# A change to a kernel

A Trainium2 kernel in raw Bass. Each change is traced through the code before it is run; then its result is given, and at the end why.

## The inputs

From the reference program:

~~~python
D_MODEL = 2048
BATCH = 1
SEQ = 256
DEPTH = 1
DEC_BATCH = 8
DEC_SEQ = 4
PAST_LEN = 1024
PAGE_SIZE = 128
GLA_HEADS = 4
GLA_DK = D_MODEL // 16
GLA_DV = D_MODEL // 8
GLA_GATE_RANK = 16
GLA_TAU = 16.0
GLA_CHUNK = 32
FOX_HEADS = 8
FOX_DH = D_MODEL // 16
Q_BLOCK = 128
N_GROUPS = 4
EXPERTS_PER_GROUP = 4
N_EXPERTS = N_GROUPS * EXPERTS_PER_GROUP
TOP_K_IN_GROUP = 2
D_EXPERT = D_MODEL // 4
RMS_EPS = 1e-6
GLA_KW = GLA_HEADS * GLA_DK
GLA_VW = GLA_HEADS * GLA_DV
FOX_W = FOX_HEADS * FOX_DH
IN_SPLIT = (GLA_KW, GLA_KW, GLA_VW, GLA_VW, GLA_GATE_RANK, FOX_W, FOX_W, FOX_W, FOX_HEADS, D_MODEL, D_MODEL)
D_IN = sum(IN_SPLIT)
kernel_name = 'hybrid_gla_fox_hmoe_step'
~~~

The reference program's inputs, by name, type and shape:

~~~text
x_prompt: float32 [1, 256, 2048]
x_sample: float32 [8, 4, 2048]
cache_k: float32 [1, 80, 128, 8, 128]
cache_v: float32 [1, 80, 128, 8, 128]
cache_logf: float32 [1, 80, 128, 8]
state_gla: float32 [1, 8, 4, 128, 256]
page_table: int32 [8, 8]
c_prompt: float32 [1, 2048]
c_sample: float32 [8, 2048]
w_ada: float32 [1, 2048, 12288]
b_ada: float32 [1, 12288]
g_norm1: float32 [1, 2048]
g_norm2: float32 [1, 2048]
g_final: float32 [2048]
w_in: float32 [1, 2048, 10264]
w_a2: float32 [1, 16, 512]
b_a: float32 [1, 512]
b_f: float32 [1, 8]
g_gla_norm: float32 [1, 256]
w_up_a: float32 [1, 1024, 2048]
w_up_b: float32 [1, 1024, 2048]
w_out: float32 [1, 2048, 2048]
w_grp: float32 [1, 2048, 4]
b_grp: float32 [1, 4]
w_exp: float32 [1, 2048, 16]
b_exp: float32 [1, 16]
w_gate_e: float32 [1, 16, 2048, 512]
w_up_e: float32 [1, 16, 2048, 512]
w_down_e: float32 [1, 16, 512, 2048]
~~~

## The kernel

This version passes the check below. Parts that the changes do not touch are left out, as marked.

~~~python
from contextlib import ExitStack
import concourse.bass as bass
from concourse import mybir
ALU = mybir.AluOpType
ACT = mybir.ActivationFunctionType
AX = mybir.AxisListType
F32 = mybir.dt.float32
I32 = mybir.dt.int32
P = 128
D = 2048
KT = D // P
TP = 256
DB, DT = 8, 4
TS = DB * DT
T = TP + TS
NC = 1 + DB
H_A, DV = 4, 256
VB = DV // P
H_B = 8
PAST, PAGE = 1024, 128
NPG = PAST // PAGE
NG, EG = 4, 4
NE = NG * EG
FE = D // 4
TT = 96
NT = T // TT
W = 64
NWIN = NE + (2 * T - NE) // W + 2
NROW = 2 * T + W
EPS = 1e-6
SCALE = float(P) ** -0.5
BIG = 1e30
N_SMALL = 10
SLOTS = 6
SLOT = 4096
COL_QB = 2 * 512 + 2 * 1024 + 16
COL_LRA = COL_QB - 16
COL_FB = COL_QB + 3 * 1024
COL_GA = COL_FB + 8
COL_GB = COL_GA + D
LEVELS = (64, 32, 16, 8, 4, 2, 1)
STEPS = {
# ... lines 43 to 56 left out
def ds(i, n):
    return bass.ds(i, n)
def build(nc, io, out):
    with ExitStack() as ctx:
        made = {}
        def sem(name):
            if name not in made:
                made[name] = ctx.enter_context(nc.semaphore(name))
            return made[name]
        reached = {name: 0 for name in STEPS}
        def step(name):
            for engine, names in STEPS.items():
                if name in names:
                    return sem(engine), names.index(name) + 1
        def reach(name):
            s, n = step(name)
            engine = [e for e, names in STEPS.items() if name in names][0]
            assert n == reached[engine] + 1, name
            reached[engine] = n
            return s
        def sb(name, shape, dt=F32):
            return ctx.enter_context(nc.sbuf_tensor(name, shape, dt))
# ... lines 79 to 101 left out
        h_rows = nc.dram_tensor("h_rows", [T, D], F32).ap()
        x_kept = nc.dram_tensor("x_kept", [P, KT * T], F32).ap()
        gates_kept = nc.dram_tensor("gates_kept", [P, 2 * KT * T], F32).ap()
        entries = nc.dram_tensor("entries", [W * NWIN, 4], F32).ap()
        r_rows = nc.dram_tensor("r_rows", [DB * H_B * NPG, PAGE], F32).ap()
        y_rows = nc.dram_tensor("y_rows", [2 * NROW, D // 2], F32).ap()
        ps = ctx.enter_context(nc.psum_tensor("ps", [P, 8, 512], F32))
        def slot(s):
            return ring[:, (s % SLOTS) * SLOT:(s % SLOTS + 1) * SLOT]
        def ztile(i, n=1):
            return z[:, i * T:(i + n) * T].rearrange("p (n t) -> p n t", t=T)
        qa, ka, va, ra = ztile(0, 4), ztile(4, 4), ztile(8, 8), ztile(16, 8)
        qb, kb, vb = ztile(24, 8), ztile(32, 8), ztile(40, 8)
# ... lines 115 to 122 left out
        xflat = xT[:, :, :].rearrange("p k t -> p (k t)")
# ... lines 124 to 129 left out
        wk = ring[:, 4 * SLOT:6 * SLOT]
# ... lines 131 to 135 left out
        def level_pair(n):
            return buf3[2 * (n % 2)], buf3[2 * (n % 2) + 1]
# ... lines 138 to 152 left out
        def state_of(b):
            first, _, o = states[(0, 0, 0, 0, 1, 1, 2, 2)[b]]
            return o[:, (b - first) * 1024:(b - first + 1) * 1024].rearrange("p (h v) -> p h v", h=H_A)
# ... lines 156 to 159 left out
        w3 = z[:, 8 * T:24 * T]
# ... lines 161 to 164 left out
        st_p = w3[:, 3640:3640 + 16]
        kbS = work2[0:TS, 0:1024]
        vbS = work2[0:TS, 1024:2048]
        ktR = wk[:, 0:8 * 512].rearrange("p (n t) -> p n t", n=8)
        pS = wk[:, 4096:4096 + 2 * 1056].rearrange("p (g n) -> p g n", g=2)
        r_rep = z[:, 32 * T:32 * T + 2 * PAST].rearrange("p (g n) -> p g n", g=2)
        pE = z[:, 32 * T + 2 * PAST:32 * T + 2 * PAST + 2 * 1056].rearrange("p (g n) -> p g n", g=2)
        pTS = w3[:, 1280:3328].rearrange("p (g n t) -> p g n t", g=2, n=8)
        pTN = w3[0:TS, 3328:3584].rearrange("p (g t) -> p g t", g=2)
        o_all = w3[:, 4300:4556].rearrange("p (g t) -> p g t", g=2)
# ... lines 175 to 180 left out
        after = rstd[:, 0:P]
        st_s = w3[:, 200:232]
        hflat = hT[:, :, :].rearrange("p k t -> p (k t)")
        def sig(g):
            return hflat[:, g % 2 * 8 * T:(g % 2 + 1) * 8 * T]
# ... lines 186 to 188 left out
        before = z[0:TT, 13600:13600 + TT]
# ... lines 190 to 217 left out
        ADA, WIN, UP, WOUT = 2, 18, 42, 50
        MOE = WOUT + 8
        EXTRA = DB
        LATER = 8
        def place(n):
            later = LATER if n >= UP and n % SLOTS < 2 else 0
            return n // SLOTS - (1 if n % SLOTS < 2 else 0) + later
        def freed(n):
            return place(n) + 1 + (EXTRA if n >= UP and n % SLOTS < 4 else 0)
        def freed_for_pages(s):
            return place(UP + s) + 1
        def filled(n):
            return 16 * (place(n) + 1)
        def used(n, turn):
            return sem(f"ring_free{n % SLOTS}"), turn + (freed(n) + 1)
        def later_place(m):
            return place(UP + m % 2) - LATER + m // 2
        def key_bank(n):
            return 5 if n == 15 else 4 + n % 3
        def key_bank_copied(n):
            before_n = [m for m in range(n - 16, n) if key_bank(m % 16) == key_bank(n)][-1]
            return before_n % 2, 8 + before_n // 2 + 1
        block = ctx.enter_context(nc.Block())
        @block.sync
        def _(sp):
            sp.dma_start(c_in[0:1, :], io["c_prompt"]).then_inc(sem("c_loaded"), 16)
            sp.dma_start(c_in[1:NC, :], io["c_sample"]).then_inc(sem("c_loaded"), 16)
            def load(dst, src):
                sp.dma_start(dst, src).then_inc(sem("small_loaded"), 16)
# ... lines 247 to 273 left out
            def store_gate(j):
                sp.wait_ge(sem("gate_copied"), j + 1)
                sp.dma_start(gates_kept[:, j * T:(j + 1) * T], stage[j % 3]).then_inc(sem(f"gate_kept{j % 3}"), 16)
# ... lines 277 to 286 left out
            def gates_back(g):
                for part in range(2):
                    sp.dma_start(sig(g)[:, part * 4 * T:(part + 1) * 4 * T],
                                 gates_kept[:, (part * KT + 4 * g) * T:(part * KT + 4 * g + 4) * T]).then_inc(sem(f"gates_back{g % 2}"), 16)
            def pages(b, s):
                name = ("cache_k", "cache_v")[s // 2]
                for n in range(4):
                    pg = sp.value_load(ptab[0:1, ds(b * NPG + (s % 2 * 4 + n), 1)], min_val=0, max_val=io["cache_k"].shape[1] - 1)
                    if n == 0:
                        if s == 2:
                            sp.wait_ge(*step("gla_scratch_free"))
                        sp.wait_ge(sem(f"ring_free{s}"), b + freed_for_pages(s))
                    sp.dma_start(slot(s)[:, n * 1024:(n + 1) * 1024],
                                 io[name][0, ds(pg, 1)].rearrange("a p h d -> (a p) (h d)")).then_inc(sem(f"kv_full{s}"), 16)
            pages(0, 0)
            pages(0, 1)
# ... lines 303 to 305 left out
            gates_back(1)
            with sp.Fori(0, DB - 1) as b:
                pages(b + 1, 0)
                pages(b, 2)
                pages(b, 3)
                pages(b + 1, 1)
            pages(DB - 1, 2)
            pages(DB - 1, 3)
            for n in range(8):
                if n == 4:
                    sp.wait_ge(*step("work_free"))
                if n == 6:
                    sp.wait_ge(sem("merged"), 1 + 4)
                    gates_back(2)
                sp.wait_ge(sem(f"ring_free{(UP + n) % SLOTS}"), freed(UP + n))
                src = io[("w_up_a", "w_up_b")[n % 2]][0, :, n // 2 * 512:(n // 2 + 1) * 512]
                sp.dma_start(slot(UP + n).rearrange("p (k n) -> p k n", k=8),
                             src.rearrange("(k p) n -> p k n", p=P)).then_inc(sem(f"ring_full{(UP + n) % SLOTS}"), 16)
            sp.wait_ge(sem("merged"), 1 + 8)
            gates_back(3)
            for n in range(8):
                j, q = n // 2, n % 2
                sp.wait_ge(sem(f"ring_free{(WOUT + n) % SLOTS}"), freed(WOUT + n))
                src = io["w_out"][0, q * 8 * P:(q + 1) * 8 * P, j * 512:(j + 1) * 512]
                sp.dma_start(slot(WOUT + n).rearrange("p (k n) -> p k n", k=8),
                             src.rearrange("(k p) n -> p k n", p=P)).then_inc(sem(f"ring_full{(WOUT + n) % SLOTS}"), 16)
            def expert(e, turn):
                for n in range(6):
                    s = (MOE + n) % SLOTS
                    sp.wait_ge(sem(f"ring_free{s}"), turn + freed(MOE + n))
                    if n < 4:
                        src = io[("w_gate_e", "w_up_e")[n % 2]][0, ds(e, 1)].rearrange("a (p k) n -> p (a k n)", p=P)[:, n // 2 * SLOT:(n // 2 + 1) * SLOT]
                    else:
                        src = io["w_down_e"][0, ds(e, 1)].rearrange("a (p k) n -> p (a k n)", p=P)[:, (n - 4) * SLOT:(n - 3) * SLOT]
                    sp.dma_start(slot(s), src).then_inc(sem(f"ring_full{s}"), 16)
# ... lines 341 to 366 left out
        def _(pool):
# ... lines 368 to 399 left out
            pool.dma_start(x_kept, xflat).then_inc(sem("x_kept"), 16)
# ... lines 401 to 403 left out
            pool.wait_ge(sem("x_kept"), 16)
# ... lines 405 to 441 left out
            for first, n, o in states:
                pool.dma_start(out["gla_sample"][0, first:first + n].rearrange("b h k v -> k b h v"),
                               o.rearrange("p (b h v) -> p b h v", b=n, h=H_A)).then_inc(sem("state_stored"), 16)
            pool.wait_ge(*step("ra_sig"))
            pool.tensor_tensor(sig8, ra, sig8, ALU.mult).then_inc(sem("gate_a_ready"), 1)
# ... lines 447 to 459 left out
            pool.tensor_tensor(oaT, oaT, sig8, ALU.mult)
            pool.drain()
            pool.sem_inc(sem("oa_final"), 1)
            pool.wait_ge(sem("state_stored"), 48)
            pool.dma_start(xflat, x_kept).then_inc(sem("x_back"), 16)
            pool.wait_ge(*step("s_new_copied"))
            r_heads = r_rows.rearrange("(m n) k -> m (n k)", n=NPG)
            for g in range(2):
                for j in range(DT):
                    pool.dma_start(r_rep[j:P:DT, g, :], r_heads[32 * g:32 * g + 32, :]).then_inc(sem(f"r_rep_full{g}"), 16)
            pool.wait_ge(*step("ob_ready"))
            pool.iota(iota_pos[:, :], pattern=[[1, T]], base=0, channel_multiplier=0, allow_small_or_imprecise_dtypes=True)
            pool.affine_select(out=before, in_=ones[0:TT, 0:TT], compare_op=ALU.is_gt, fill=0.0, base=0,
                               pattern=[[1, TT]], channel_multiplier=-1)
            for s in range(4):
# ... lines 475 to 488 left out
            for c in range(NT):
                for s in range(2):
                    pool.indirect_dma_start(entries, bass.IndirectOffsetOnAxis(ap=pos_i[:, 2 * c + s:2 * c + s + 1], axis=0),
                                            entry[:, c, s, :], None).then_inc(sem("entries_put"), 16)
            def gather(w):
                pool.tensor_copy(take, listed_i[0:W, ds(2 * w, 1)])
                pool.drain()
                pool.indirect_dma_start(hg, None, h_rows, bass.IndirectOffsetOnAxis(ap=take, axis=0)).then_inc(sem("hg_full"), 16)
# ... lines 497 to 513 left out
            pool.wait_ge(sem("state_stored"), 48)
            pool.wait_ge(sem("kv_stored"), 6 * 16)
        @block.tensor
        def _(pe):
            def mm(o, lhsT, rhs, start, stop, free=False):
                return nc.tensor.matmul(o, lhsT, rhs, start=start, stop=stop, skip_group_check=free)
            def release(name, count, *slots):
                pe.wait_ge(sem(name), count)
                for s in slots:
                    pe.sem_inc(sem(f"ring_free{s % SLOTS}"), 1)
            def tr(o, i):
                n = i.shape[0]
                return nc.tensor.transpose(o, i, ident[0:n, 0:n])
# ... lines 527 to 548 left out
            def turn(section, row, bank):
                pe.wait_ge(sem("mod_row_ready"), section + 1)
                for jt in range(4):
                    last = tr(ps[:, bank, jt * P:(jt + 1) * P], mod_row[:, row, jt * P:(jt + 1) * P])
                last.then_inc(sem("mod_turned"), 1)
# ... lines 554 to 760 left out
            for i in range(H_B + 1):
# ... lines 762 to 775 left out
                if i >= 1:
# ... lines 777 to 792 left out
                    last.then_inc(sem("fox_pv"), 1)
            pe.wait_ge(sem("fox_out"), H_B)
            for g in range(2):
                for c in range(4):
# ... lines 797 to 800 left out
            last.then_inc(reach("s_new_ready"), 1)
            pe.wait_ge(*step("s_new_copied"))
            pe.wait_ge(sem("gate_copied"), 32)
            def turn_keys(b, r):
                g, half = r % 2, r // 2
                if g == 0:
                    pe.wait_ge(sem(f"kv_full{half}"), b * 64 + 64)
                for c in range(4):
                    n = 4 * r + c
                    e, count = key_bank_copied(n)
                    pe.wait_ge(sem(f"kt_copied{e}"), b * 8 + count)
                    w = slot(half)
                    for pgi in range(4):
                        last = tr(ps[:, key_bank(n), pgi * PAGE:(pgi + 1) * PAGE],
                                  w[:, pgi * 1024 + (4 * g + c) * P:pgi * 1024 + (4 * g + c + 1) * P])
                    last.then_inc(sem("kt_turned_s"), 1)
                if g == 1:
                    release("kt_turned_s", b * 16 + 4 * (r + 1), half)
            def score(b, r):
                g, half = r % 2, r // 2
                pe.wait_ge(sem("kt_copied0"), b * 8 + (8 + 2 * (r + 1)))
                pe.wait_ge(sem("kt_copied1"), b * 8 + (8 + 2 * (r + 1)))
                for c in range(4):
                    last = mm(ps[32 * c:32 * c + 32, 2 * g + half, :], qb[:, 4 * g + c, TP:T], ktR[:, 4 * (r % 2) + c, :], True, True)
                last.then_inc(sem("s_scored"), 1)
            def sample_sequence(b, more):
                score(b, 0)
                turn_keys(b, 2)
                score(b, 1)
                turn_keys(b, 3)
                score(b, 2)
                score(b, 3)
                if more:
                    turn_keys(b + 1, 0)
                    turn_keys(b + 1, 1)
                pe.wait_ge(sem("o_all_ready"), b + 1)
                for g in range(2):
                    pe.wait_ge(sem("s_prob"), b * 2 + (g + 1))
                    for q in range(2):
                        for n in range(4):
                            last = tr(ps[:, 2 * g + q, n * P:(n + 1) * P], pE[:, g, (4 * q + n) * P:(4 * q + n + 1) * P])
                        last.then_inc(sem("pt_turned"), 1)
                pe.wait_ge(sem("kt_copied0"), b * 8 + (20 if more else 15))
                for g in range(2):
                    last = tr(ps[0:TS, 4, g * P:(g + 1) * P], pE[:, g, PAST:PAST + TS])
                last.then_inc(sem("pt_turned"), 1)
                for s in (2, 3):
                    pe.wait_ge(sem(f"kv_full{s}"), b * 64 + 64)
                for g in range(2):
                    pe.wait_ge(sem("pt_copied0"), b * 3 + (1 + 2 * g))
                    pe.wait_ge(sem("pt_copied1"), b * 2 + (g + 1))
                    for n in range(NPG):
                        for c in range(4):
                            h = 4 * g + c
                            v = slot(2 + n // 4)[:, (n % 4) * 1024 + h * P:(n % 4) * 1024 + (h + 1) * P]
                            mm(ps[32 * c:32 * c + 32, 7, g * P:(g + 1) * P], pTS[:, g, n, 32 * c:32 * c + 32], v, n == 0, False)
                    if g == 0:
                        pe.wait_ge(sem("pt_copied0"), b * 3 + 3)
                        pe.sem_inc(sem("pt_seen"), 1)
                    for c in range(4):
                        h = 4 * g + c
                        last = mm(ps[32 * c:32 * c + 32, 7, g * P:(g + 1) * P], pTN[:, g, 32 * c:32 * c + 32],
                                  vbS[:, h * P:(h + 1) * P], False, True)
                last.then_inc(sem("o_b_ready"), 1)
                release("o_b_ready", b + 1, 2, 3)
            turn_keys(0, 0)
            turn_keys(0, 1)
            with pe.Fori(0, DB - 1) as b:
                sample_sequence(b, True)
            sample_sequence(DB - 1, False)
            pe.wait_ge(sem("o_all_ready"), DB + 1)
            for g in range(2):
                last = tr(ps[:, 0, g * P:(g + 1) * P], o_all[:, g, :])
# ... lines 874 to 876 left out
            for n in range(32):
# ... lines 878 to 886 left out
                if t == 3:
                    release("up_tile", n + 1, at)
            pe.wait_ge(sem("merged"), 17)
            for n in range(KT):
                j, t = n // 4, n % 4
# ... lines 892 to 962 left out
            def turn_rows():
                for k in range(KT):
                    last = tr(ps[:, 1 + k // 8, (k % 8) * W:(k % 8 + 1) * W], hg.rearrange("t (p k) -> t k p", k=KT)[:, k, :])
                last.then_inc(sem("hs_turned"), 1)
# ... lines 967 to 1005 left out
        def _(act):
            def f(o, i, func, **kw):
                return nc.scalar.activation(o, i, func, **kw)
# ... lines 1009 to 1024 left out
            def win_round(i):
                for n in range(1, 12, 2):
                    act.wait_ge(sem("win_tile"), i * 12 + (n + 1))
                    f(z[:, ds(i * (12 * T) + n * T, T)], ps[:, n % 6, 0:T], ACT.Copy).then_inc(sem("win_bank_free1"), 1)
                    if n == 11:
                        act.wait_ge(sem("mod_summed"), i + 3)
                        act.wait_ge(sem("mod_turned"), i + 2)
                        f(mod_row[:, 2, :], ps[:, 7, :], ACT.Copy).then_inc(sem("mod_row_ready"), 1)
# ... lines 1033 to 1036 left out
            def keep_gates(*tiles):
                for j in tiles:
                    act.wait_ge(sem("gate_tile"), j + 1)
                    if j >= 3:
                        act.wait_ge(sem(f"gate_kept{j % 3}"), 16 * (j // 3))
                    f(stage[j % 3], ps[:, 7 - j % 2, 0:T], ACT.Copy).then_inc(sem("gate_copied"), 1)
# ... lines 1043 to 1083 left out
                             accum_out=st_p[:, 8 + 4 * (h % 2) + q:8 + 4 * (h % 2) + q + 1])
                last.then_inc(sem("fox_exp"), 1)
                keep_gates(*((), (26,), (27,), (), (28,), (29,), (30,), (31,))[h])
            def copy_keys(b, used, *batches):
                for n in batches:
                    act.wait_ge(sem("kt_turned_s"), b * 16 + (n + 1))
                    if used is not None:
                        act.wait_ge(sem("s_scored"), used)
                    f(ktR[:, 4 * (n // 4 % 2) + n % 4, :], ps[:, key_bank(n), :], ACT.Copy).then_inc(sem("kt_copied1"), 1)
            def sample_sequence(b, more):
                copy_keys(b, b * 4 + 1, 9, 11)
                copy_keys(b, b * 4 + 2, 13, 15)
                for g in range(2):
                    act.wait_ge(sem("s_max"), b * 2 + (g + 1))
                    f(pE[:, g, :], pS[:, g, :], ACT.Exp, scale=-1.0, bias=st_s[:, 4 * g:4 * g + 1],
                      accum_out=st_s[:, 24 + g:25 + g]).then_inc(sem("s_prob"), 1)
                    if more and g == 0:
                        copy_keys(b + 1, b * 4 + 3, 1)
                if more:
                    copy_keys(b + 1, b * 4 + 3, 3)
                    copy_keys(b + 1, b * 4 + 4, 5, 7)
                for g in range(2):
                    act.wait_ge(sem("pt_turned"), b * 5 + (2 * g + 2))
                    f(pTS[:, g, 4:8, :], ps[:, 2 * g + 1, :].rearrange("p (n t) -> p n t", n=4), ACT.Copy).then_inc(sem("pt_copied1"), 1)
            act.wait_ge(sem("oa_final"), 1)
            copy_keys(0, None, 1, 3, 5, 7)
            with act.Fori(0, DB - 1) as b:
                sample_sequence(b, True)
            sample_sequence(DB - 1, False)
            for g in range(4):
                act.wait_ge(sem(f"gates_back{g % 2}"), 32 * (g // 2 + 1))
                f(sig(g), sig(g), ACT.Sigmoid).then_inc(sem("gate_sig"), 1)
            act.wait_ge(sem("merged"), 17)
            act.dma_start(wrt[:, :, 0:4], io["w_grp"][0].rearrange("(k p) n -> p k n", p=P)).then_inc(sem("router_loaded"), 16)
            act.dma_start(wrt[:, :, 4:20], io["w_exp"][0].rearrange("(k p) n -> p k n", p=P)).then_inc(sem("router_loaded"), 16)
# ... lines 1119 to 1123 left out
            for k in range(KT):
                act.wait_ge(sem("h2_scaled"), k + 1)
                f(hT[:, k, 0:TP], hT[:, k, 0:TP], ACT.Identity, bias=modT[:, 48 + k, 0:1]).then_inc(sem("h2_shifted"), 1)
            for n in range(12):
                act.wait_ge(sem("htok_turned"), n + 1)
                f(hTok[:, n // 4, (n % 4) * 512:(n % 4 + 1) * 512], ps[0:TT, 2 + n % 4, :], ACT.Copy).then_inc(sem("htok_copied"), 1)
            act.wait_ge(sem("rt_shifted"), 1)
            f(rt[:, 400:412], rt[:, 400:412], ACT.Exp).then_inc(sem("rt_exp"), 1)
            act.wait_ge(sem("rt_shifted"), 2)
            f(rt[:, 420:423], rt[:, 420:423], ACT.Exp).then_inc(sem("rt_exp"), 1)
# ... lines 1134 to 1141 left out
            def copy_rows(n):
                act.wait_ge(sem("hs_turned"), n)
                for a in range(2):
                    last = f(hs[:, 8 * a:8 * a + 8, :], ps[:, 1 + a, :].rearrange("p (k t) -> p k t", t=W), ACT.Copy)
                last.then_inc(sem("hs_ready"), 1)
# ... lines 1147 to 1155 left out
            for c in range(3):
                n = P if c < 2 else TS
                act.wait_ge(sem("x3_ready"), c + 1)
                f(y_b[0:n, c, :], y_a[0:n, c, :], ACT.Square, accum_out=tok_ss[0:n, c:c + 1]).then_inc(sem("x3_squared"), 1)
                act.wait_ge(sem("x3_squared"), c + 1)
                f(tok_rs[0:n, c:c + 1], tok_ss[0:n, c:c + 1], ACT.Sqrt, scale=1.0 / D, bias=eps_col[0:n]).then_inc(sem("x3_root"), 1)
        @block.vector
        def _(v):
            def tt(o, a, b, op):
                return nc.vector.tensor_tensor(o, a, b, op)
            def tsc(o, a, s1, s2, op0, op1=None):
                return nc.vector.tensor_scalar(o, a, s1, s2, op0) if op1 is None else nc.vector.tensor_scalar(o, a, s1, s2, op0, op1)
            def stt(o, a, s, b, op0, op1):
                return nc.vector.scalar_tensor_tensor(out=o, in0=a, scalar=s, in1=b, op0=op0, op1=op1)
            def copy(o, a):
                return nc.vector.tensor_copy(o, a)
            for name, n in (("late_free0", 1), ("late_free1", 1), ("win_bank_free0", 3), ("win_bank_free1", 3),
                            ("up_bank_free", 8), ("gate_up_read", 1),
                            ("merged", 1), ("o_all_ready", 1), ("kt_copied0", 8), ("kt_copied1", 8),
                            *((f"ring_free{s}", 1) for s in range(SLOTS)),
                            ("y_bank_free", 1), ("y_out_free", 1)):
                v.sem_inc(sem(name), n)
# ... lines 1178 to 1193 left out
            def add_bias(section, bank):
                v.wait_ge(sem("mod_turned"), section + 1)
                at = section * KT
                at = slice(at, at + KT) if isinstance(section, int) else ds(at, KT)
                o = modT[:, at, :].rearrange("p (c t) n -> p t c n", c=4)
                s = ps[:, bank, :].rearrange("p (t c n) -> p t c n", t=4, c=4)[:, :, :, 0:NC]
                bias = vcol[:, at].rearrange("p (c t) -> p t c", c=4).unsqueeze(3).to_broadcast([P, 4, 4, NC])
                tt(o, s, bias, ALU.add).then_inc(sem("mod_ready"), 1)
# ... lines 1202 to 1220 left out
            def win_round(i):
                for n in range(0, 12, 2):
                    v.wait_ge(sem("win_tile"), i * 12 + (n + 1))
                    copy(z[:, ds(i * (12 * T) + n * T, T)], ps[:, n % 6, 0:T]).then_inc(sem("win_bank_free0"), 1)
                add_bias(i + 2, 6)
# ... lines 1226 to 1315 left out
            def halves(n):
                b = LEVELS[n]
                tm = T if b <= 2 else TP
                ql, kl = level_pair(n)
                return [a[:, :, 0:tm].rearrange("p h (n two t) -> p h n two t", two=2, t=b) for a in (cum, ql, kl, qa, ka)]
            def exponents(n):
                b = LEVELS[n]
                cv, qv, kv, _, _ = halves(n)
                if n >= 2:
                    v.wait_ge(sem("level_scored"), n - 1)
                for h in range(H_A):
                    ref = cv[:, h, :, 0, b - 1:b].to_broadcast([P, (T if b <= 2 else TP) // (2 * b), b])
                    tt(qv[:, h, :, 1, :], cv[:, h, :, 1, :], ref, ALU.subtract)
                    last = tt(kv[:, h, :, 0, :], ref, cv[:, h, :, 0, :], ALU.subtract)
                last.then_inc(sem("level_rel"), 1)
# ... lines 1331 to 1367 left out
            v.sem_inc(reach("kt_copied"), 1)
# ... lines 1369 to 1386 left out
            def mask_keys(b):
                tsc(kms[b % 2], ktS, own_seq[0:TS, b:b + 1], None, ALU.mult).then_inc(sem("km_ready"), 1)
# ... lines 1389 to 1425 left out
            v.wait_ge(sem("state_stored"), 48)
# ... lines 1427 to 1484 left out
            nc.vector.tensor_reduce(st_s[:, 16:18], pS[:, :, PAST:PAST + TS], AX.X, ALU.min)
            v.drain()
            v.sem_inc(reach("s_new_copied"), 1)
            def copy_keys(b, used, *batches):
                for n in batches:
                    v.wait_ge(sem("kt_turned_s"), b * 16 + (n + 1))
                    if used is not None:
                        v.wait_ge(sem("s_scored"), used)
                    copy(ktR[:, 4 * (n // 4 % 2) + n % 4, :], ps[:, key_bank(n), :]).then_inc(sem("kt_copied0"), 1)
            def sample_sequence(b, more):
                copy_keys(b, b * 4 + 1, 8, 10)
                copy_keys(b, b * 4 + 2, 12, 14)
                for g in range(2):
                    v.wait_ge(sem("s_scored"), b * 4 + (3 + g))
                    v.wait_ge(sem(f"r_rep_full{g}"), 64)
                    v.sem_inc(sem("score_seen"), 1)
                    nc.vector.tensor_tensor_reduce(pS[:, g, 0:PAST].rearrange("p (a n) -> p a n", a=2), ps[:, 2 * g:2 * g + 2, :],
                                                   r_rep[:, g, :].rearrange("p (a n) -> p a n", a=2), 1.0, st_s[:, 16 + g:17 + g],
                                                   ALU.add, ALU.min, st_s[:, 4 * g:4 * g + 1])
                    v.drain()
                    v.sem_inc(sem("s_max"), 1)
                if more:
                    copy_keys(b + 1, b * 4 + 3, 0, 2)
                    copy_keys(b + 1, b * 4 + 4, 4, 6)
                for g in range(2):
                    v.wait_ge(sem("pt_turned"), b * 5 + (2 * g + 1))
                    copy(pTS[:, g, 0:4, :], ps[:, 2 * g, :].rearrange("p (n t) -> p n t", n=4)).then_inc(sem("pt_copied0"), 1)
                v.wait_ge(sem("pt_turned"), b * 5 + 5)
                copy(pTN, ps[0:TS, 4, 0:2 * P].rearrange("p (g t) -> p g t", g=2)).then_inc(sem("pt_copied0"), 1)
                nc.vector.reciprocal(st_s[:, 26:28], st_s[:, 24:26])
                v.drain()
                tsc(st_s[:, 26:28], st_s[:, 26:28], own_seq[:, ds(b, 1)], None, ALU.mult)
                v.drain()
                v.wait_ge(sem("o_b_ready"), b + 1)
                for g in range(2):
                    last = stt(o_all[:, g, :], ps[:, 7, g * P:(g + 1) * P], st_s[:, 26 + g:27 + g], o_all[:, g, :], ALU.mult, ALU.add)
                v.drain()
                v.sem_inc(sem("o_all_ready"), 1)
            copy_keys(0, None, 0, 2, 4, 6)
            with v.Fori(0, DB - 1) as b:
                sample_sequence(b, True)
            sample_sequence(DB - 1, False)
            v.wait_ge(*step("o_all_turned"))
            copy(obT[:, :, TP:T].rearrange("p (g c) t -> p g c t", g=2), ps[:, 0, 0:2 * P].rearrange("p (g c t) -> p g c t", g=2, c=4))
            v.drain()
            v.sem_inc(reach("ob_ready"), 1)
            v.sem_inc(reach("work_free"), 1)
            for n in range(32):
# ... lines 1533 to 1539 left out
                if kind:
                    tt(mgT[:, 4 * g + t, :], mine[:, t, :], mine[:, 4 + t, :], ALU.add).then_inc(sem("merged"), 1)
            v.wait_ge(sem("x_back"), 16)
            def gated_add(k, bank, gate):
                stt(xT[:, k, 0:TP], ps[:, bank, 0:TP], modT[:, gate + k, 0:1], xT[:, k, 0:TP], ALU.mult, ALU.add)
                tt(shifted[:, :].rearrange("p (b t) -> p b t", t=DT), ps[:, bank, TP:T].rearrange("p (b t) -> p b t", t=DT),
                   modT[:, gate + k, 1:NC].unsqueeze(2).to_broadcast([P, DB, DT]), ALU.mult)
                v.drain()
                tt(xT[:, k, TP:T], xT[:, k, TP:T], shifted[:, :], ALU.add)
                v.drain()
# ... lines 1550 to 1572 left out
            def spread(a):
                return a.unsqueeze(2).to_broadcast([TT, NT, 4])
            def red(o, i, op):
                return nc.vector.tensor_reduce(o, i, AX.X, op)
            def first_max(o, i, m):
                red(m, i, ALU.max)
                v.drain()
                tt(o, i, spread(m), ALU.is_equal)
                v.drain()
                tt(o, o, ramp[0:TT, :].unsqueeze(1).to_broadcast([TT, NT, 4]), ALU.mult)
                v.drain()
                red(mx, o, ALU.max)
                v.drain()
                tt(o, ramp[0:TT, :].unsqueeze(1).to_broadcast([TT, NT, 4]), spread(mx), ALU.is_equal)
                v.drain()
            def outer(o, group, inner):
                return tt(o, group.unsqueeze(3).to_broadcast([TT, NT, NG, EG]), inner.unsqueeze(2).to_broadcast([TT, NT, NG, EG]), ALU.mult)
# ... lines 1590 to 1693 left out
            def finish(c):
                n = P if c < 2 else TS
                v.wait_ge(sem("x3_root"), c + 1)
                nc.vector.reciprocal(tok_rs[0:n, c:c + 1], tok_rs[0:n, c:c + 1])
                v.drain()
                stt(y_a[0:n, c, :], y_a[0:n, c, :], tok_rs[0:n, c:c + 1], gf_row[0:n, :], ALU.mult, ALU.mult).then_inc(sem("out_ready"), 1)
# ... lines 1700 to 1710 left out
_INS = ["x_prompt", "x_sample", "cache_k", "cache_v", "cache_logf", "state_gla", "page_table", "c_prompt", "c_sample",
        "w_ada", "b_ada", "g_norm1", "g_norm2", "g_final", "w_in", "w_a2", "b_a", "b_f", "g_gla_norm", "w_up_a",
        "w_up_b", "w_out", "w_grp", "b_grp", "w_exp", "b_exp", "w_gate_e", "w_up_e", "w_down_e"]
_OUTS = [("y_prompt", (1, TP, D)), ("y_sample", (DB, DT, D)), ("k_prompt", (1, 1, TP, H_B, P)), ("v_prompt", (1, 1, TP, H_B, P)),
         ("logf_prompt", (1, 1, TP, H_B)), ("gla_prompt", (1, 1, H_A, P, DV)), ("k_sample", (1, DB, DT, H_B, P)),
         ("v_sample", (1, DB, DT, H_B, P)), ("logf_sample", (1, DB, DT, H_B)), ("gla_sample", (1, DB, H_A, P, DV))]
def kernel(**inputs):
# ... lines 1718 to 1723 left out
    for name in _INS:
        a = _np.ascontiguousarray(inputs[name])
        arrays[f"in_{name}_dram"] = a
        io[name] = nc.dram_tensor(f"in_{name}_dram", a.shape, _mybir.dt.from_np(a.dtype), kind="ExternalInput").ap()
    for name, shape in _OUTS:
        out[name] = nc.dram_tensor(f"out_{name}_dram", shape, _mybir.dt.float32, kind="ExternalOutput").ap()
# ... lines 1730 to 1733 left out
~~~

## The check

Each version is built for the chip and then run in the instruction-level simulator with its race detector on. The run must end, and the outputs must be finite and agree with the reference within bounds. A version can fail by a data race, a semaphore race, a deadlock, NaN or inf, wrong values, a read of memory that it has not written, or a refusal by the build. The simulator fills memory that was never written with NaN and refuses most reads of bytes that still belong to an earlier tile.

## Change 1, to the kernel above

~~~diff
--- before.py
+++ after.py
@@ -165,9 +165,11 @@
         st_p = w3[:, 3640:3640 + 16]
         kbS = work2[0:TS, 0:1024]
         vbS = work2[0:TS, 1024:2048]
-        ktR = wk[:, 0:8 * 512].rearrange("p (n t) -> p n t", n=8)
-        pS = wk[:, 4096:4096 + 2 * 1056].rearrange("p (g n) -> p g n", g=2)
+        kT = wk.rearrange("p (r n e) -> p r n e", r=4, n=4)
+        q4 = w3[:, 240:240 + 1024].rearrange("p (h b t) -> p h b t", h=H_B, b=4)
+        pS = xflat[:, 0:2 * 1056].rearrange("p (g n) -> p g n", g=2)
         r_rep = z[:, 32 * T:32 * T + 2 * PAST].rearrange("p (g n) -> p g n", g=2)
+        r_turn = xflat[:, 2112:2112 + 2 * PAST].rearrange("p (g n) -> p g n", g=2)
         pE = z[:, 32 * T + 2 * PAST:32 * T + 2 * PAST + 2 * 1056].rearrange("p (g n) -> p g n", g=2)
         pTS = w3[:, 1280:3328].rearrange("p (g n t) -> p g n t", g=2, n=8)
         pTN = w3[0:TS, 3328:3584].rearrange("p (g t) -> p g t", g=2)
@@ -232,11 +234,6 @@
             return sem(f"ring_free{n % SLOTS}"), turn + (freed(n) + 1)
         def later_place(m):
             return place(UP + m % 2) - LATER + m // 2
-        def key_bank(n):
-            return 5 if n == 15 else 4 + n % 3
-        def key_bank_copied(n):
-            before_n = [m for m in range(n - 16, n) if key_bank(m % 16) == key_bank(n)][-1]
-            return before_n % 2, 8 + before_n // 2 + 1
         block = ctx.enter_context(nc.Block())
         @block.sync
         def _(sp):
@@ -306,9 +303,9 @@
             gates_back(1)
             with sp.Fori(0, DB - 1) as b:
                 pages(b + 1, 0)
+                pages(b + 1, 1)
                 pages(b, 2)
                 pages(b, 3)
-                pages(b + 1, 1)
             pages(DB - 1, 2)
             pages(DB - 1, 3)
             for n in range(8):
@@ -460,14 +457,13 @@
             pool.tensor_tensor(oaT, oaT, sig8, ALU.mult)
             pool.drain()
             pool.sem_inc(sem("oa_final"), 1)
-            pool.wait_ge(sem("state_stored"), 48)
-            pool.dma_start(xflat, x_kept).then_inc(sem("x_back"), 16)
             pool.wait_ge(*step("s_new_copied"))
             r_heads = r_rows.rearrange("(m n) k -> m (n k)", n=NPG)
             for g in range(2):
                 for j in range(DT):
                     pool.dma_start(r_rep[j:P:DT, g, :], r_heads[32 * g:32 * g + 32, :]).then_inc(sem(f"r_rep_full{g}"), 16)
             pool.wait_ge(*step("ob_ready"))
+            pool.dma_start(xflat, x_kept).then_inc(sem("x_back"), 16)
             pool.iota(iota_pos[:, :], pattern=[[1, T]], base=0, channel_multiplier=0, allow_small_or_imprecise_dtypes=True)
             pool.affine_select(out=before, in_=ones[0:TT, 0:TT], compare_op=ALU.is_gt, fill=0.0, base=0,
                                pattern=[[1, TT]], channel_multiplier=-1)
@@ -801,73 +797,59 @@
             last.then_inc(reach("s_new_ready"), 1)
             pe.wait_ge(*step("s_new_copied"))
             pe.wait_ge(sem("gate_copied"), 32)
-            def turn_keys(b, r):
-                g, half = r % 2, r // 2
-                if g == 0:
-                    pe.wait_ge(sem(f"kv_full{half}"), b * 64 + 64)
-                for c in range(4):
-                    n = 4 * r + c
-                    e, count = key_bank_copied(n)
-                    pe.wait_ge(sem(f"kt_copied{e}"), b * 8 + count)
-                    w = slot(half)
-                    for pgi in range(4):
-                        last = tr(ps[:, key_bank(n), pgi * PAGE:(pgi + 1) * PAGE],
-                                  w[:, pgi * 1024 + (4 * g + c) * P:pgi * 1024 + (4 * g + c + 1) * P])
-                    last.then_inc(sem("kt_turned_s"), 1)
-                if g == 1:
-                    release("kt_turned_s", b * 16 + 4 * (r + 1), half)
-            def score(b, r):
-                g, half = r % 2, r // 2
-                pe.wait_ge(sem("kt_copied0"), b * 8 + (8 + 2 * (r + 1)))
-                pe.wait_ge(sem("kt_copied1"), b * 8 + (8 + 2 * (r + 1)))
-                for c in range(4):
-                    last = mm(ps[32 * c:32 * c + 32, 2 * g + half, :], qb[:, 4 * g + c, TP:T], ktR[:, 4 * (r % 2) + c, :], True, True)
-                last.then_inc(sem("s_scored"), 1)
-            def sample_sequence(b, more):
-                score(b, 0)
-                turn_keys(b, 2)
-                score(b, 1)
-                turn_keys(b, 3)
-                score(b, 2)
-                score(b, 3)
-                if more:
-                    turn_keys(b + 1, 0)
-                    turn_keys(b + 1, 1)
-                pe.wait_ge(sem("o_all_ready"), b + 1)
+            def score(b):
+                pe.wait_ge(sem("pt_copied0"), b * 3)
+                pe.wait_ge(sem("pt_copied1"), b * 2)
+                for r in range(4):
+                    half, g = r // 2, r % 2
+                    pe.wait_ge(sem("keys_turned"), b * 4 + (r + 1))
+                    pe.sem_inc(sem("keys_seen"), 1)
+                    for part in range(4):
+                        for a in range(4):
+                            for c in range(4):
+                                rows = slice(32 * a, 32 * a + 32)
+                                k0 = c * P + 32 * part
+                                last = mm(ps[32 * c:32 * c + 32, a, (2 * g + half) * P:(2 * g + half + 1) * P], q4[rows, 4 * g + c, part, :],
+                                          kT[rows, r, :, k0:k0 + 32], part == 0, part == 3)
+                    last.then_inc(sem("s_scored"), 1)
+            def turn_probs(b):
+                pe.wait_ge(sem("s_max"), b * 2 + 2)
                 for g in range(2):
-                    pe.wait_ge(sem("s_prob"), b * 2 + (g + 1))
+                    pe.wait_ge(sem("s_prob"), b * 4 + (2 * g + 2))
                     for q in range(2):
                         for n in range(4):
                             last = tr(ps[:, 2 * g + q, n * P:(n + 1) * P], pE[:, g, (4 * q + n) * P:(4 * q + n + 1) * P])
                         last.then_inc(sem("pt_turned"), 1)
-                pe.wait_ge(sem("kt_copied0"), b * 8 + (20 if more else 15))
                 for g in range(2):
                     last = tr(ps[0:TS, 4, g * P:(g + 1) * P], pE[:, g, PAST:PAST + TS])
                 last.then_inc(sem("pt_turned"), 1)
-                for s in (2, 3):
-                    pe.wait_ge(sem(f"kv_full{s}"), b * 64 + 64)
+            def weigh_values(b):
+                pe.wait_ge(sem("o_all_ready"), b + 1)
+                pe.wait_ge(sem("pt_copied0"), b * 3 + 3)
+                pe.wait_ge(sem("pt_copied1"), b * 2 + 2)
+                for half in range(2):
+                    pe.wait_ge(sem(f"kv_full{2 + half}"), b * 64 + 64)
+                    for g in range(2):
+                        for n in range(4 * half, 4 * half + 4):
+                            for c in range(4):
+                                h = 4 * g + c
+                                v = slot(2 + half)[:, (n % 4) * 1024 + h * P:(n % 4) * 1024 + (h + 1) * P]
+                                last = mm(ps[32 * c:32 * c + 32, 6 + g, 0:P], pTS[:, g, n, 32 * c:32 * c + 32], v, n == 0, False)
+                    last.then_inc(sem(f"ring_free{2 + half}"), 1)
                 for g in range(2):
-                    pe.wait_ge(sem("pt_copied0"), b * 3 + (1 + 2 * g))
-                    pe.wait_ge(sem("pt_copied1"), b * 2 + (g + 1))
-                    for n in range(NPG):
-                        for c in range(4):
-                            h = 4 * g + c
-                            v = slot(2 + n // 4)[:, (n % 4) * 1024 + h * P:(n % 4) * 1024 + (h + 1) * P]
-                            mm(ps[32 * c:32 * c + 32, 7, g * P:(g + 1) * P], pTS[:, g, n, 32 * c:32 * c + 32], v, n == 0, False)
-                    if g == 0:
-                        pe.wait_ge(sem("pt_copied0"), b * 3 + 3)
-                        pe.sem_inc(sem("pt_seen"), 1)
                     for c in range(4):
                         h = 4 * g + c
-                        last = mm(ps[32 * c:32 * c + 32, 7, g * P:(g + 1) * P], pTN[:, g, 32 * c:32 * c + 32],
+                        last = mm(ps[32 * c:32 * c + 32, 6 + g, 0:P], pTN[:, g, 32 * c:32 * c + 32],
                                   vbS[:, h * P:(h + 1) * P], False, True)
                 last.then_inc(sem("o_b_ready"), 1)
-                release("o_b_ready", b + 1, 2, 3)
-            turn_keys(0, 0)
-            turn_keys(0, 1)
+            pe.wait_ge(sem("q4_ready"), 1)
+            score(0)
+            turn_probs(0)
             with pe.Fori(0, DB - 1) as b:
-                sample_sequence(b, True)
-            sample_sequence(DB - 1, False)
+                score(b + 1)
+                weigh_values(b)
+                turn_probs(b + 1)
+            weigh_values(DB - 1)
             pe.wait_ge(sem("o_all_ready"), DB + 1)
             for g in range(2):
                 last = tr(ps[:, 0, g * P:(g + 1) * P], o_all[:, g, :])
@@ -1084,32 +1066,19 @@
                              accum_out=st_p[:, 8 + 4 * (h % 2) + q:8 + 4 * (h % 2) + q + 1])
                 last.then_inc(sem("fox_exp"), 1)
                 keep_gates(*((), (26,), (27,), (), (28,), (29,), (30,), (31,))[h])
-            def copy_keys(b, used, *batches):
-                for n in batches:
-                    act.wait_ge(sem("kt_turned_s"), b * 16 + (n + 1))
-                    if used is not None:
-                        act.wait_ge(sem("s_scored"), used)
-                    f(ktR[:, 4 * (n // 4 % 2) + n % 4, :], ps[:, key_bank(n), :], ACT.Copy).then_inc(sem("kt_copied1"), 1)
-            def sample_sequence(b, more):
-                copy_keys(b, b * 4 + 1, 9, 11)
-                copy_keys(b, b * 4 + 2, 13, 15)
+            def sample_sequence(b):
                 for g in range(2):
                     act.wait_ge(sem("s_max"), b * 2 + (g + 1))
-                    f(pE[:, g, :], pS[:, g, :], ACT.Exp, scale=-1.0, bias=st_s[:, 4 * g:4 * g + 1],
-                      accum_out=st_s[:, 24 + g:25 + g]).then_inc(sem("s_prob"), 1)
-                    if more and g == 0:
-                        copy_keys(b + 1, b * 4 + 3, 1)
-                if more:
-                    copy_keys(b + 1, b * 4 + 3, 3)
-                    copy_keys(b + 1, b * 4 + 4, 5, 7)
+                    f(pE[:, g, PAST:PAST + TS], pS[:, g, PAST:PAST + TS], ACT.Exp, scale=-1.0, bias=st_s[:, 4 * g:4 * g + 1],
+                      accum_out=st_s[:, 28 + g:29 + g]).then_inc(sem("s_prob"), 1)
+                    f(pE[:, g, 0:PAST].rearrange("p (n a i) -> p a n i", n=NPG, a=4), pS[:, g, 0:PAST].rearrange("p (a n i) -> p a n i", n=NPG, a=4),
+                      ACT.Exp, scale=-1.0, bias=st_s[:, 4 * g:4 * g + 1], accum_out=st_s[:, 24 + g:25 + g]).then_inc(sem("s_prob"), 1)
                 for g in range(2):
                     act.wait_ge(sem("pt_turned"), b * 5 + (2 * g + 2))
                     f(pTS[:, g, 4:8, :], ps[:, 2 * g + 1, :].rearrange("p (n t) -> p n t", n=4), ACT.Copy).then_inc(sem("pt_copied1"), 1)
             act.wait_ge(sem("oa_final"), 1)
-            copy_keys(0, None, 1, 3, 5, 7)
-            with act.Fori(0, DB - 1) as b:
-                sample_sequence(b, True)
-            sample_sequence(DB - 1, False)
+            with act.Fori(0, DB) as b:
+                sample_sequence(b)
             for g in range(4):
                 act.wait_ge(sem(f"gates_back{g % 2}"), 32 * (g // 2 + 1))
                 f(sig(g), sig(g), ACT.Sigmoid).then_inc(sem("gate_sig"), 1)
@@ -1171,7 +1140,7 @@
                 return nc.vector.tensor_copy(o, a)
             for name, n in (("late_free0", 1), ("late_free1", 1), ("win_bank_free0", 3), ("win_bank_free1", 3),
                             ("up_bank_free", 8), ("gate_up_read", 1),
-                            ("merged", 1), ("o_all_ready", 1), ("kt_copied0", 8), ("kt_copied1", 8),
+                            ("merged", 1), ("o_all_ready", 1),
                             *((f"ring_free{s}", 1) for s in range(SLOTS)),
                             ("y_bank_free", 1), ("y_out_free", 1)):
                 v.sem_inc(sem(name), n)
@@ -1485,45 +1454,61 @@
             nc.vector.tensor_reduce(st_s[:, 16:18], pS[:, :, PAST:PAST + TS], AX.X, ALU.min)
             v.drain()
             v.sem_inc(reach("s_new_copied"), 1)
-            def copy_keys(b, used, *batches):
-                for n in batches:
-                    v.wait_ge(sem("kt_turned_s"), b * 16 + (n + 1))
-                    if used is not None:
-                        v.wait_ge(sem("s_scored"), used)
-                    copy(ktR[:, 4 * (n // 4 % 2) + n % 4, :], ps[:, key_bank(n), :]).then_inc(sem("kt_copied0"), 1)
-            def sample_sequence(b, more):
-                copy_keys(b, b * 4 + 1, 8, 10)
-                copy_keys(b, b * 4 + 2, 12, 14)
+            for part in range(4):
+                for a in range(4):
+                    last = copy(q4[32 * a:32 * a + 32, :, part, :], qb[32 * part:32 * part + 32, :, TP:T])
+            last.then_inc(sem("q4_ready"), 1)
+            def turn_keys(b, again=True):
+                for r in range(4):
+                    half, g = r // 2, r % 2
+                    if g == 0:
+                        v.wait_ge(sem(f"kv_full{half}"), b * 64 + 64)
+                    if again:
+                        v.wait_ge(sem("s_scored"), b * 4 + (r - 3))
+                    nc.vector.transpose(kT[:, r], slot(half).rearrange("p (n g e) -> p n g e", n=4, g=2)[:, :, g]).then_inc(sem("keys_turned"), 1)
+                    if g == 1:
+                        v.wait_ge(sem("keys_turned"), b * 4 + (r + 1))
+                        v.sem_inc(sem(f"ring_free{half}"), 1)
+            def find_max(b):
+                v.wait_ge(sem("s_scored"), b * 4 + 4)
+                v.sem_inc(sem("score_seen"), 1)
                 for g in range(2):
-                    v.wait_ge(sem("s_scored"), b * 4 + (3 + g))
-                    v.wait_ge(sem(f"r_rep_full{g}"), 64)
-                    v.sem_inc(sem("score_seen"), 1)
-                    nc.vector.tensor_tensor_reduce(pS[:, g, 0:PAST].rearrange("p (a n) -> p a n", a=2), ps[:, 2 * g:2 * g + 2, :],
-                                                   r_rep[:, g, :].rearrange("p (a n) -> p a n", a=2), 1.0, st_s[:, 16 + g:17 + g],
+                    nc.vector.tensor_tensor_reduce(pS[:, g, 0:PAST].rearrange("p (a m) -> p a m", a=4), ps[:, 0:4, g * 256:(g + 1) * 256],
+                                                   r_turn[:, g, :].rearrange("p (a m) -> p a m", a=4), 1.0, st_s[:, 16 + g:17 + g],
                                                    ALU.add, ALU.min, st_s[:, 4 * g:4 * g + 1])
                     v.drain()
                     v.sem_inc(sem("s_max"), 1)
-                if more:
-                    copy_keys(b + 1, b * 4 + 3, 0, 2)
-                    copy_keys(b + 1, b * 4 + 4, 4, 6)
+            def copy_probs(b):
                 for g in range(2):
                     v.wait_ge(sem("pt_turned"), b * 5 + (2 * g + 1))
                     copy(pTS[:, g, 0:4, :], ps[:, 2 * g, :].rearrange("p (n t) -> p n t", n=4)).then_inc(sem("pt_copied0"), 1)
                 v.wait_ge(sem("pt_turned"), b * 5 + 5)
                 copy(pTN, ps[0:TS, 4, 0:2 * P].rearrange("p (g t) -> p g t", g=2)).then_inc(sem("pt_copied0"), 1)
-                nc.vector.reciprocal(st_s[:, 26:28], st_s[:, 24:26])
+                tt(st_s[:, 26:28], st_s[:, 24:26], st_s[:, 28:30], ALU.add)
+                v.drain()
+                nc.vector.reciprocal(st_s[:, 26:28], st_s[:, 26:28])
                 v.drain()
                 tsc(st_s[:, 26:28], st_s[:, 26:28], own_seq[:, ds(b, 1)], None, ALU.mult)
                 v.drain()
+            def add_out(b):
                 v.wait_ge(sem("o_b_ready"), b + 1)
                 for g in range(2):
-                    last = stt(o_all[:, g, :], ps[:, 7, g * P:(g + 1) * P], st_s[:, 26 + g:27 + g], o_all[:, g, :], ALU.mult, ALU.add)
+                    last = stt(o_all[:, g, :], ps[:, 6 + g, 0:P], st_s[:, 26 + g:27 + g], o_all[:, g, :], ALU.mult, ALU.add)
                 v.drain()
                 v.sem_inc(sem("o_all_ready"), 1)
-            copy_keys(0, None, 0, 2, 4, 6)
+            turn_keys(0, False)
+            for g in range(2):
+                v.wait_ge(sem(f"r_rep_full{g}"), 64)
+                copy(r_turn[:, g, :].rearrange("p (a n i) -> p a n i", a=4, n=NPG), r_rep[:, g, :].rearrange("p (n a i) -> p a n i", n=NPG, a=4))
+            v.drain()
+            find_max(0)
+            copy_probs(0)
             with v.Fori(0, DB - 1) as b:
-                sample_sequence(b, True)
-            sample_sequence(DB - 1, False)
+                turn_keys(b + 1)
+                find_max(b + 1)
+                add_out(b)
+                copy_probs(b + 1)
+            add_out(DB - 1)
             v.wait_ge(*step("o_all_turned"))
             copy(obT[:, :, TP:T].rearrange("p (g c) t -> p g c t", g=2), ps[:, 0, 0:2 * P].rearrange("p (g c t) -> p g c t", g=2, c=4))
             v.drain()
~~~

### Trace

1. The diff in order.
 - Views: `ktR` and the `wk` home of `pS` go. `kT` takes all of `wk` (slots 4 and 5), `q4` takes w3[240:1264], `pS` takes xflat[0:2112] and `r_turn` takes xflat[2112:4160].
 - `key_bank` and `key_bank_copied` go.
 - sp: `pages(b + 1, 1)` moves ahead of `pages(b, 2)`.
 - pool: the `x_back` DMA moves behind `ob_ready`; its `state_stored` wait goes.
 - PE: `score`, `turn_probs` and `weigh_values` use banks 0-3, 0-4 and 6-7.
 - ACT: key copies go, and each Exp is split in two, with sums in st_s[24+g] and st_s[28+g].
 - DVE: `q4` copies, `turn_keys` by 32x32 transpose, `r_turn`, `find_max`, `copy_probs`, `add_out`. The initial increments of `kt_copied0/1` go.

2. Sizes. `wk` is 2*4096 = 8192 = 4*4*512, exact for `kT`. `xflat` is 16*288 = 4608, and 2112+2048 = 4160 fits. `q4` is 8*4*32 = 1024, ending at 1264; `pTS` starts at 1280 and `st_s` ends at 232. Columns 28 and 29 lie in its 32. No overlap among these views.

3. Is the key layout right? The DVE page says its transpose works on 32x32 blocks. Row 32a+i, column c*128+32*part+k of `kT[:, r, n]` receives key 32a+k, dimension c*128+32*part+i. `q4[32a+i, h, part, t]` holds qb[32*part+i, h, TP+t]. The product over i, added over the four parts, is the full dot product of 128 dimensions. The output goes to partitions 32c, bank a, column (2g+half)*128 + n*32 + k, so g*256 + page*32 + k over 8 pages. `find_max` reads `ps[:, 0:4, g * 256:(g + 1) * 256]` as (a, page, i). `r_turn` is filled from (n a i) as (a n i), which matches. The Exp writes through `"p (n a i) -> p a n i"`, restoring key order within each page, and the value matmuls need that order. The values agree.

4. Do the accumulation flags survive? Inside one r, sixteen groups are open, each in its own bank a and quadrant c. The Trainium skill's PSUM page says `first_mm` clears bits over the bank and the written quadrants only, not data. So starting r=1 at columns 256:384 leaves the finished values of r=0 at 0:128. The interleaving over part touches no other group's region. In `weigh_values`, g=0 is in bank 6 and g=1 in bank 7, so both may stay open across the halves.

5. Do row tiles meet in a bank? The same page warns of two TensorE writes from different row tiles into one bank. In `score` bank a gets only rows 32a; the following transposes use all 128 rows. The `pTN` matmul on rows 0:32 follows full-row matmuls, which share its row group. Nothing overlaps. Operand starts 0/32/64/96 are those named by the TensorE page, and both operands use the same `rows`.

6. Are `kT` rewrites ordered? For b=1, r=0: `v.wait_ge(sem("s_scored"), b * 4 + (r - 3))` is 1, that is score r=0 of sequence 0. r=3 waits 4. For b=7, r=3 it is 28, the last score of sequence 6. PE waits `keys_turned` at b*4+r+1, raised only by DVE. Slot release: DVE waits for its own second transpose of a half and then increments `ring_free{half}`, once per half and sequence, 8 in all, equal to EXTRA. Slots 2 and 3 get one from the last matmul per half, also 8. The increments of `ring_free0` pass from PE to DVE through a load that waited for the earlier ones and a `kv_full` wait.

7. Can the reordered loads stall? sp at b=0: pages(1,0) and pages(1,1) need `turn_keys(0)`, which needs only the loads issued before the loop. Then pages(0,2) and pages(0,3). At b=3: pages(4,0) needs `turn_keys(3)`, in DVE's loop trip 2 and behind `add_out(1)`, whose values were loaded in sp trip 1. pages(3,2) needs `weigh_values(2)`, whose pages came in sp trip 2. At the end pages(7,2) needs `weigh_values(6)`. No cycle.

8. PE and DVE against each other. Start: score(0), turn_probs(0) against turn_keys(0), find_max(0), copy_probs(0). Trip 0: PE score(1) waits `pt_copied0` 3 and `pt_copied1` 2, both from copy_probs(0) and ACT trip 0. DVE then find_max(1) on `s_scored` 8, `add_out(0)` on `o_b_ready` 1. PE weigh_values(0) waits `o_all_ready` 1, the initial increment. turn_probs(1) waits `s_max` 4 and `s_prob` 6, 8; copy_probs(1) waits 6, 8 and 10. Last: weigh_values(7) waits 8, add_out(7) brings 9, which equals the final DB+1. The counts close.

9. Are probabilities overwritten early? `pE` for b+1 is written after `s_max`, which follows `s_scored` for b+1, which PE issues behind turn_probs(b); TensorE completes in order. `pS` for b+1 is written after copy_probs(b) saw `pt_turned`, which PE raised after `s_prob` 4b+4. `pTS`: DVE writes after `o_b_ready`, and ACT after `pt_turned` of transposes behind weigh_values(b). st_s[26:28] of b is used in add_out(b) before copy_probs(b+1). st_s[28:30] is written by ACT before `s_prob` 4b+1 and 4b+3, hence before the added `tt`. The drains stand between the dependent DVE operations.

10. Bank conflicts? find_max(b+1) reads banks 0-3 while PE runs weigh_values(b) in 6 and 7. DVE copies banks 0 and 2, ACT 1 and 3, each after its own bank's `pt_turned`. Score(b+1) waits both copies. Bank 4 is held by `pt_copied0` 3(b+1). Banks 6 and 7 held gates, closed by `gate_copied` 32. None is left.

11. Who owned xflat before? `x_kept` was saved and waited for. The dropped pool wait on `state_stored` suggests states lay there; DVE has `v.wait_ge(sem("state_stored"), 48)` ahead of the section ending in the `pS` tail reduction. `ob_ready` follows that wait, so the moved `x_back` is behind it, and behind all reads of `pS` and `r_turn`. DVE waits `x_back` before `gated_add`. The lines writing the `pS` tail are left out; the diff leaves them unchanged.

12. Who owned wk[6208:8192] and w3[240:1264]? Those views are on left-out lines. DVE's wait for PE's `s_new_ready`, on a left-out line, places earlier PE reads ahead. Whether pool's `sig8` or `oaT` touches these columns, or xflat, is not printed: ACT waits `oa_final` and printed DVE lines do not. That remains a possible race without evidence.

13. Operands. The transpose reads [128, 4, 512] from SBUF with both extents divisible by 32. The copies for `q4` move 32 partitions between starts at multiples of 32. The reduction has one PSUM input and one SBUF input. The Exp views have three free dimensions. `q4_ready` is raised by the last in-order copy and waited for before score(0).

14. Forecast: no printed line yields a fault. The riskiest new access is DVE's `pS` in xflat, closed by its `state_stored` wait in front and the `ob_ready` wait before `x_back`. The residue is a race with pool scratch on left-out lines. The version is expected to pass.

Verdict before the run: it passes the check (chance of passing: 72 in 100).

### Result

The version passed the check. It also gave the right result on a Trainium2 chip.

## Why change 1 passed

A near version failed with a data race:

~~~text
PsumBankConflict: PSUM bank conflict (core 0): PE WRITE(ps) and the earlier DVE READ(ps) both use PSUM bank 0, partitions 0-31, and nothing orders them: the earlier instruction is DVE instruction #458 and engine PE is only synchronized with DVE instructions through #457.
[cut]
~~~

From that version to this one:

~~~diff
--- before.py
+++ after.py
@@ -814,4 +814,5 @@
                     last.then_inc(sem("s_scored"), 1)
             def turn_probs(b):
+                pe.wait_ge(sem("s_max"), b * 2 + 2)
                 for g in range(2):
                     pe.wait_ge(sem("s_prob"), b * 4 + (2 * g + 2))
~~~

The easiest place to break is the hand-over of banks 0-3 from DVE to PE. In `find_max`, each pass over g reads all four banks: `ps[:, 0:4, g * 256:(g + 1) * 256]`. In `turn_probs`, the g=0 transposes write banks 0 and 1. Their wait on `s_prob` at b*4+2 proves only that ACT finished both g=0 Exps, which needed `s_max` at b*2+1. The g=1 reduction may then still be reading columns 256:512 of banks 0 and 1, which those transposes overwrite along with columns 0:256. `pe.wait_ge(sem("s_max"), b * 2 + 2)` closes this, because DVE raises that count only after the g=1 reduction and its `v.drain()`.

The near version lacks exactly this line. Its message names a PE write against an earlier DVE read in bank 0, partitions 0-31, with PE synchronized through #457 but not #458. #458 is likely the g=1 reduction of `find_max(0)`. The g=1 transposes were covered even there, since `s_prob` at b*4+4 implies `s_max` at b*2+2.

The deciding rule is the message's: two engines on one bank and quadrant must be ordered. The Trainium skill's PSUM page says the same, disjoint columns included, and gives wrong data and an error as the result on the chip. The near version on a chip: not run. The passing version was correct on the chip.

The trace in hindsight. The pass rests on steps 3, 4, 6, 8 and 10: layout, flags, semaphore counts and banks. The decisive wait appears only as a number in step 8, "turn_probs(1) waits `s_max` 4". Step 10 pairs `find_max(b+1)` with `weigh_values(b)` in banks 6 and 7, but omits the g=1 reduction against the g=0 transposes in banks 0 and 1, so the closest risk was not argued. Step 12 rested on left-out lines for pool scratch in `wk`, w3 and xflat, and step 11 partly on the unprinted write of the `pS` tail. The clean check settles the doubt about races there for the simulator. The chip result shows right output, not the absence of every race.

To carry over. When a reduction per group reads every PSUM bank and the next stage reuses those banks, check that the first overwrite waits for the last group's read, since a wait on the first group's downstream result does not cover it.
